# A change to a kernel

A Trainium2 kernel in raw Bass. Each change is traced through the code before it is run; then its result is given, and at the end why.

## The inputs

From the reference program:

~~~python
D_MODEL = 2048
BATCH = 1
SEQ = 512
DEPTH = 1
HEAD_DIM = 64
DIFF_HEADS = D_MODEL // 4 // (2 * HEAD_DIM)
FOX_HEADS = D_MODEL // 4 // HEAD_DIM
NSA_HEADS = D_MODEL // 2 // HEAD_DIM
NSA_GROUPS = 4
NSA_HPG = NSA_HEADS // NSA_GROUPS
CMP_BLOCK = 32
CMP_STRIDE = 16
CMP_HIDDEN = 256
SEL_BLOCK = 64
SEL_TOPK = 16
WINDOW = 512
QBLK = 128
NUM_BUCKETS = 32
MAX_DISTANCE = 128
N_GROUPS = 8
EXPERTS_PER_GROUP = 8
N_EXPERTS = N_GROUPS * EXPERTS_PER_GROUP
TOP_K_EXPERTS = 2
D_EXPERT = D_MODEL // 8
MOE_CHUNK = 128
RMS_EPS = 1e-6
NEG_INF = -1e30
SEL_FORCE = 1e4
D_IN = sum(SPLIT_SIZES)
D_MIX = DIFF_HEADS * 2 * HEAD_DIM + FOX_HEADS * HEAD_DIM + NSA_HEADS * HEAD_DIM
kernel_name = "hybrid_diff_fox_nsa_hmoe"
_drawn_inputs = setup_inputs
def setup_inputs(seed: int = 0) -> dict:
    key = jax.random.key(seed)
    ks = jax.random.split(key, 24)
    def nrm(k, shape, scale):
        return jax.random.normal(k, shape, jnp.float32) * scale
    return {
        "x": nrm(ks[0], (BATCH, SEQ, D_MODEL), 1.0),
        "ln1": 1.0 + nrm(ks[1], (DEPTH, D_MODEL), 0.02),
        "w_in": nrm(ks[2], (DEPTH, D_MODEL, D_IN), D_MODEL ** -0.5),
        "diff_lambda": nrm(ks[3], (DEPTH, 4, HEAD_DIM), 0.1),
        "diff_subln": 1.0 + nrm(ks[4], (DEPTH, 2 * HEAD_DIM), 0.02),
        "fox_bf": 1.0 + 3.0 * jax.random.uniform(ks[5], (DEPTH, FOX_HEADS), jnp.float32),
        "cmp_pos_k": nrm(ks[6], (DEPTH, CMP_BLOCK, HEAD_DIM), 0.1),
        "cmp_w1_k": nrm(ks[7], (DEPTH, CMP_BLOCK * HEAD_DIM, CMP_HIDDEN), (CMP_BLOCK * HEAD_DIM) ** -0.5),
        "cmp_w2_k": nrm(ks[8], (DEPTH, CMP_HIDDEN, HEAD_DIM), CMP_HIDDEN ** -0.5),
        "cmp_pos_v": nrm(ks[9], (DEPTH, CMP_BLOCK, HEAD_DIM), 0.1),
        "cmp_w1_v": nrm(ks[10], (DEPTH, CMP_BLOCK * HEAD_DIM, CMP_HIDDEN), (CMP_BLOCK * HEAD_DIM) ** -0.5),
        "cmp_w2_v": nrm(ks[11], (DEPTH, CMP_HIDDEN, HEAD_DIM), CMP_HIDDEN ** -0.5),
        "t5_table": nrm(ks[12], (NUM_BUCKETS, DIFF_HEADS + NSA_HEADS), 0.5),
        "w_out": nrm(ks[13], (DEPTH, D_MIX, D_MODEL), D_MIX ** -0.5),
        "ln2": 1.0 + nrm(ks[14], (DEPTH, D_MODEL), 0.02),
        "router_group_w": nrm(ks[15], (DEPTH, D_MODEL, N_GROUPS), D_MODEL ** -0.5),
        "router_group_b": nrm(ks[16], (DEPTH, N_GROUPS), 0.01),
        "router_expert_w": nrm(ks[17], (DEPTH, D_MODEL, N_EXPERTS), D_MODEL ** -0.5),
        "router_expert_b": nrm(ks[18], (DEPTH, N_EXPERTS), 0.01),
        "w_gate": nrm(ks[19], (DEPTH, N_EXPERTS, D_MODEL, D_EXPERT), D_MODEL ** -0.5),
        "w_up": nrm(ks[20], (DEPTH, N_EXPERTS, D_MODEL, D_EXPERT), D_MODEL ** -0.5),
        "w_down": nrm(ks[21], (DEPTH, N_EXPERTS, D_EXPERT, D_MODEL), D_EXPERT ** -0.5),
        "ln_f": 1.0 + nrm(ks[22], (D_MODEL,), 0.02),
    }
def setup_inputs(seed=0):
    import zlib
    import numpy as np
    out = dict(_drawn_inputs(seed))
    spreads = {}
    factors = {'diff_lambda': 8.0,
     'diff_subln': 13.616,
     'cmp_pos_k': 42.181,
     'router_group_b': 16.552,
     'router_expert_b': 27.818,
     'ln_f': 7.974,
     'cmp_w1_k': 2.998,
     'cmp_w2_k': 2.75,
     'cmp_pos_v': 4.65,
     'ln2': 5.193}
    for name, (base, spread) in spreads.items():
        noise = np.random.default_rng([zlib.crc32(name.encode()), seed]).standard_normal(out[name].shape)
        drawn = base * np.exp(spread * noise) if base else spread * noise
        out[name] = __import__('jax').numpy.asarray(drawn.astype(out[name].dtype))
    for name, factor in factors.items():
        out[name] = (out[name] * factor).astype(out[name].dtype)
    return out
~~~

## The kernel

This version passes the check below. Parts that the changes do not touch are left out, as marked.

~~~python
import math
from contextlib import ExitStack
import numpy as np
import concourse.bass as bass
from concourse import mybir
F32 = mybir.dt.float32
F32R = mybir.dt.float32r
BF16 = mybir.dt.bfloat16
I32 = mybir.dt.int32
U32 = mybir.dt.uint32
ALU = mybir.AluOpType
ACT = mybir.ActivationFunctionType
AX_X = mybir.AxisListType.X
P = 128
D = 2048
T = 512
NT = T // P
KT = D // P
HD = 64
# ... lines 20 to 33 left out
N_GROUPS = 8
PER_GROUP = 8
E_ALL = N_GROUPS * PER_GROUP
D_EXPERT = D // 8
EPS = 1e-6
# ... lines 39 to 65 left out
STEPS = {"diff": DIFF_STEPS, "fox": FOX_STEPS, "nsa": NSA_STEPS}
UNITS = 4
assert DIFF_HEADS == UNITS and FOX_HEADS == 2 * UNITS and GROUPS == UNITS
HEADS = [(kind, u) for kind in ("diff", "fox", "nsa") for u in range(UNITS)]
ALL = [(g, kind, HEADS[g][1], pr, qb) for g in range(len(HEADS)) for kind, pr, qb in STEPS[HEADS[g][0]]]
START = [[step[0] for step in ALL].index(g) for g in range(len(HEADS))] + [len(ALL)]
FOX0, NSA0 = START[UNITS], START[2 * UNITS]
LOOK = 3
# ... lines 74 to 110 left out
def fillings():
    out = [([], []) for _ in range(len(ALL))]
    for g in range(len(HEADS) - 1):
        lo, hi = max(START[g] - LOOK, 0), START[g + 1] - LOOK
        slots = [(n, half) for n in range(lo, hi) for half in range(2 if len(STEPS[HEADS[g][0]]) == NT else 1)]
# ... lines 116 to 123 left out
        slots = slots[:-1]
# ... lines 125 to 146 left out
def split_parts():
    places = [(n, half) for n in range(len(ALL)) for half in range(2)]
    begins, ends = {}, {}
    for z, (n, half) in enumerate(places):
        for tile, lo, hi, _ in FILL[n][half]:
# ... lines 152 to 156 left out
    for i in range(SPLIT_V, ALL_TILES):
        window = [z for z in range(ends[i - 2] + 1, begins[i]) if places[z][0] < NSA0 or places[z][1] == 1]
# ... lines 159 to 164 left out
CAP = 64
PASSES = T // CAP
PER = PER_GROUP
SLOTS = 6
CHUNKS = 3 * E_ALL
# ... lines 170 to 175 stand in the diff
def loads_before(n):
    return sum(slot_of(i) == slot_of(n) for i in range(n))
# ... lines 178 to 228 left out
        if not all(isinstance(x, int) for x in counts):
# ... lines 230 to 237 left out
def hybrid_block_moe_kernel(nc, x_in, ln1, w_in, diff_lambda, diff_subln, fox_bf, cmp_pos_k, cmp_w1_k,
# ... lines 239 to 241 left out
    with ExitStack() as ctx:
# ... lines 243 to 251 left out
        KB = 256
        X0, HT0, MIX0, RING0, AT0, END = 0, 32 * KB, 64 * KB, 96 * KB, 128 * KB, 188 * KB
        arena, rounded = {}, {}
        for name, a, b in (("x", X0, HT0), ("ht", HT0, MIX0), ("mix", MIX0, RING0), ("ring", RING0, AT0), ("at", AT0, END)):
            place = -(-nc.sbuf_base // 32) * 32
            arena[a, b] = sb(f"{name}_region", [P, b - a])
            rounded[a, b] = nc.alloc_sbuf_tensor_at(f"{name}_rounded", [P, b - a], F32R, offset=place)
        def region(at, *shape, memory=arena):
            n = int(np.prod(shape))
            (a, whole), = [(a, t) for (a, b), t in memory.items() if a <= at and at + n <= b]
            flat = whole[:, at - a:at - a + n]
            if len(shape) == 1:
                return flat
            names = "abcd"[:len(shape)]
            return flat.rearrange(f"p ({' '.join(names)}) -> p {' '.join(names)}",
                                  **{k: v for k, v in zip(names[1:], shape[1:])})
# ... lines 268 to 294 left out
        chunk = [region(a, D_EXPERT * KT) for a in (AT0 + 12 * KB, AT0 + 28 * KB, AT0 + 44 * KB, X0, X0 + 16 * KB, RING0)]
# ... lines 296 to 303 stand in the diff
        y_sb = region(RING0 + 24 * KB, 2, T)
        pick = region(RING0 + 28 * KB, PER * CAP, memory=rounded)
# ... lines 306 to 358 left out
        ln2_sb = tiny(KT)
        ss4 = tiny(NT)
        fms = tiny(1)
# ... lines 362 to 366 left out
        row_rstd = tiny(N_GROUPS)
# ... lines 368 to 386 left out
        top1, top2 = tops[:, 0], tops[:, 1]
        marks = region(AT0 + 7 * KB + 3 * KB // 4, 2, NT, 2 * E_ALL)
        e_log = region(RING0 + 24 * KB, NT, E_ALL)
        cand = region(RING0 + 25 * KB, NT, E_ALL)
# ... lines 391 to 394 left out
        banks = psum("banks", [P, 8, T])
        S = banks[:, 0:4, :].rearrange("p (a b) t -> p a b t", a=2)
        PT = banks[:, 4:6, :]
        O = banks[:, 6, :].rearrange("p (a b c) -> p a b c", a=2, b=2)
        PJ = banks[:, 7, :]
        acc = banks[:, 0:4, :]
        first_banks = (banks[:, 6, :], PJ, banks[:, 2, :], banks[:, 3, :])
        later_banks = (banks[:, 6, :], PT[:, 0, :], PT[:, 1, :])
        whole_banks = (banks[:, 6, :], PJ, PT[:, 0, :], PT[:, 1, :])
        def ends_all(c, g, e8):
            return isinstance(c, int) and isinstance(g, int) and (g, e8) == (N_GROUPS - 1, PER - 1)
        def begins_all(c, g):
            return isinstance(c, int) and isinstance(g, int) and g == 0
        unit0 = {FIRST[0] + 1: S[:, 0, 0, :], FIRST[0] + 2: S[:, 1, 0, :]}
        lam_tmp = sb("lam_tmp", [P, 2, HD])
        g_tmp = sb("g_tmp", [P, 6, NT, N_GROUPS])
        r_tmp = sb("r_tmp", [P, 12, NT])
        revi = sb("revi", [P, E_ALL])
# ... lines 413 to 458 left out
        g_copied, xg_in, out_landed = sem("g_copied"), [sem(f"xg_in{b}") for b in range(2)], sem("out_landed")
        split_a, split_v, own_slots, pick_ready, picked = (sem("split_a"), sem("split_v"), sem("own_slots"),
                                                           sem("pick_ready"), sem("picked"))
        xT_a, xT_v = sem("xT_a"), sem("xT_v")
        ex_in = [sem(f"ex_in{s}") for s in range(SLOTS)]
        piece_in, tail_in = [sem(f"piece_in{k}") for k in range(4)], [sem(f"tail_in{m}") for m in range(2)]
        half_down, first_spread = sem("half_down"), sem("first_spread")
# ... lines 466 to 468 left out
        y_a, y_v, spread_built, spread_done = sem("y_a"), sem("y_v"), sem("spread_built"), sem("spread_done")
        acc_added, acc_squared, f_sum, f_ms, f_root, f_rec, f_out = (
            sem("acc_added"), sem("acc_squared"), sem("f_sum"), sem("f_ms"), sem("f_root"), sem("f_rec"), sem("f_out"))
# ... lines 472 to 495 left out
        def _(sp):
            for t in range(NT):
                sp.dma_start(x_first[:, t, :], x_rows[:, t, :]).then_inc(x_in_sem[t], 16)
                if t == 0:
                    sp.dma_start(ln1_row, row_to_all(ln1, 0, D)).then_inc(ln1_in, 16)
# ... lines 501 to 592 left out
            for n in range(2, SLOTS):
                load_chunk(n)
# ... lines 595 to 600 stand in the diff
            sp.wait_ge(logits_ready, 1)
            sp.dma_start(second_up, up_rows[:, 2, :]).then_inc(once_in[1], 16)
            for n in range(SLOTS + len(ONCE), CHUNKS - 3):
                chunk_used(n)
                load_chunk(n)
                if n == 15:
                    sp.wait_ge(gu_done, 3)
                    sp.dma_start(lnf_sb, row_to_all(ln_f, 0, D)).then_inc(lnf_in, 16)
# ... lines 609 to 643 left out
        def _(pool):
# ... lines 645 to 670 left out
            def gather(c, g, i, b):
                pool.wait_ge(idx_ready, c + 1)
                pool.wait_ge(out_landed, 16 * (c * N_GROUPS + g - 1) if not isinstance(g, int) or g > 0 else 16 * N_GROUPS * c)
                fence(c, g)
                nc.gpsimd.tensor_copy(g_idx[b][:], idx_i[:, bass.ds(g, 1)]).then_inc(g_copied, 1)
                pool.wait_ge(g_copied, c * N_GROUPS + g + 1)
                fence(c, g)
                pool.indirect_dma_start(
                    xg[b], None, x2_dram, bass.IndirectOffsetOnAxis(ap=g_idx[b][:].bitcast(U32), axis=0),
                    bounds_check=T - 1, oob_is_err=False).then_inc(xg_in[b], 16)
# ... lines 681 to 706 left out
        def _(pe):
            mm = nc.tensor.matmul
# ... lines 709 to 739 left out
            def turn(n, width=P):
# ... lines 741 to 793 left out
            def scores(n):
# ... lines 795 to 801 left out
                for half in range(2):
                    rows = slice(half * HD, (half + 1) * HD)
                    cols = slice(qb * P, (qb + 1) * P)
# ... lines 805 to 812 left out
                if kind == "both":
                    W = (qb + 1) * P
                    for win in range(2):
                        for half in range(2):
                            rows = slice(half * HD, (half + 1) * HD)
# ... lines 818 to 831 left out
            def values(n):
# ... lines 833 to 846 left out
                else:
# ... lines 848 to 850 left out
                    for j, (part, kb) in enumerate(blocks):
                        for half in range(2):
                            rows = slice(half * HD, (half + 1) * HD)
                            cols = {"fox": rows, "slc": slice(0, HD), "win": slice(HD, P)}[part]
# ... lines 855 to 987 left out
            for t in range(NT):
                for i in range(t + 1):
                    ins = mm(PT[:, 1, t * E_ALL:(t + 1) * E_ALL], before_b[:] if i == t else ones_b[:],
                             chosen[:, i, :], start=i == 0, stop=i == t)
            for i in range(NT):
                ins = mm(PT[:, 0, 0:E_ALL], ones_b[:], chosen[:, i, :], start=i == 0, stop=i == NT - 1)
# ... lines 994 to 997 left out
            def pick_half(h):
                pe.wait_ge(pick_ready, 1)
                pe.wait_ge(idx_ready, 1)
                if h:
# ... lines 1002 to 1038 stand in the diff
                if isinstance(c, int):
                    n = 3 * (g * PER + e8) + kind
                    if n in ONCE:
                        pe.wait_ge(once_in[kind], 32 - 16 * kind)
                        parts = second_gate if kind == 0 else (second_up[:, 0:D], second_up[:, D:])
# ... lines 1044 to 1050 left out
            def spread_rows(c, g, e8):
                e = c * E_ALL + g * PER + e8
                pe.wait_ge(y_a, e + 1)
                if not ends_all(c, g, e8):
                    pe.wait_ge(y_v, e + 1)
                pe.wait_ge(spread_built, e + 1)
                if e8 == 0:
                    pe.wait_ge(acc_added, (c * N_GROUPS + g) * NT)
                fence(c, g)
                for m in range(2):
                    if m == 1 and ends_all(c, g, e8):
                        pe.wait_ge(y_v, e + 1)
                    for side in range(2):
                        rows = slice(side * CAP, (side + 1) * CAP)
                        ins = mm(acc[:, 2 * side + m, :], spread[e8 % 2][rows, :], y_sb[rows, m, :],
                                 start=e8 == 0, stop=e8 == PER - 1)
# ... lines 1067 to 1086 stand in the diff
                    mm(PJ[0:CAP, 0:D_EXPERT], x, gate[j], start=j == 0, stop=j == KT - 1)
                    ins = mm(PJ[CAP:2 * CAP, 0:D_EXPERT], x, up[j], start=j == 0, stop=j == KT - 1)
                ins.then_inc(gu_done, 1)
                if marks_after:
# ... lines 1091 to 1096 stand in the diff
                fence(c, g)
                for j in range(2):
# ... lines 1099 to 1102 left out
                if e8 == PER // 2 - 1 and begins_all(c, g):
                    pe.wait_ge(xT_a, 16)
                    pe.wait_ge(xT_v, 16)
# ... lines 1106 to 1109 left out
                for m in range(2):
                    if ends_all(c, g, e8):
                        pe.wait_ge(tail_in[m], 16)
                    for j in range(2):
                        for side in range(2):
                            ins = mm(PT[side * CAP:(side + 1) * CAP, m, :], hidT[:, j, :],
                                     down[:, j, (2 * side + m) * T:(2 * side + m + 1) * T],
                                     start=j == 0, stop=j == 1)
# ... lines 1118 to 1133 stand in the diff
                with pe.Fori(1, PASSES + 1) as c:
# ... lines 1135 to 1145 stand in the diff
        def _(act):
            fn = nc.scalar.activation
# ... lines 1148 to 1151 left out
            def round_tile(n):
# ... lines 1153 to 1156 left out
                fn(w_high[n % 2][:, :, 0:width], ring[n % RING][:, :, 0:width], ACT.Copy).then_inc(w_rounded, 1)
# ... lines 1158 to 1160 left out
            def round_rows(t):
                for j in range(4):
                    g = 4 * t + j
                    act.wait_ge(hT_transposed, g + 1)
                    fn(hT_high[:, 4 * j:4 * j + 4, t * P:(t + 1) * P],
                       S[:, g // 2 % 2, g % 2, :].rearrange("p (a b) -> p a b", a=4), ACT.Copy).then_inc(hT_rounded, 1)
# ... lines 1167 to 1177 left out
            def take_out(n):
                g, name, _ = COLUMNS[n]
                if name == "misc":
                    act.wait_ge(projected, n + 1)
                    fn(turning[0:MISC, :], PJ[0:MISC, :], ACT.Copy).then_inc(staged_a, 1)
# ... lines 1183 to 1187 left out
                if name == "v":
                    fn(turning, PJ[:], ACT.Copy).then_inc(staged_a, 1)
# ... lines 1190 to 1198 left out
            def take_turned(n):
# ... lines 1200 to 1203 left out
                fn(v_live[g % 3].rearrange("p t n -> p (t n)"), PJ[:], ACT.Copy).then_inc(staged_a, 1)
# ... lines 1205 to 1209 left out
            fn(strip_sb[0:T5_HEADS, :], Oflat[0:T5_HEADS, 0:STRIP], ACT.Copy, scale=-1.0).then_inc(strip_copied, 1)
# ... lines 1211 to 1218 left out
            fn(fg[:].rearrange("p t n -> p (t n)"), PJ[:, 0:NT * MISC], ACT.Copy).then_inc(staged_a, 1)
            act.wait_ge(staged_a, 2)
            fn(gates, fg[:, :, FOX_HEADS:], ACT.Exp, scale=-1.0).then_inc(g_exp, 1)
# ... lines 1222 to 1225 left out
            fn(fz[:, 1], fz[:, 1], ACT.Exp, scale=-1.0).then_inc(f_exp, 1)
# ... lines 1227 to 1237 left out
            fn(negc_sb[0:FOX_HEADS, :], PT[0:FOX_HEADS, 1, :], ACT.Copy, scale=-1.0).then_inc(cum_copied_a, 1)
            act.wait_ge(gelu_in, 1)
            fn(gl_a, gl_a, ACT.Tanh, scale=math.sqrt(2 / math.pi)).then_inc(gelu_tanh, 1)
# ... lines 1241 to 1264 left out
            def copy_pT(n):
# ... lines 1266 to 1268 left out
                fn(cmp_pT if kind == "cmp" else pT[:, 0, 0:w], PT[:, 0, 0:w], ACT.Copy).then_inc(pT_copied_a, 1)
# ... lines 1270 to 1276 left out
            def out_copy(n):
                g, kind, u, pr, qb = ALL[n]
                cols = slice(qb * P, (qb + 1) * P)
# ... lines 1280 to 1289 left out
            def round_mix(c):
                act.wait_ge(out_done, OUTS[START[4 * c] if c < 3 else ALL_STEPS])
                fn(mixT_high_r[:, 4 * c:4 * c + 4, :], mixT[:, 4 * c:4 * c + 4, :], ACT.Copy).then_inc(mix_high, 1)
# ... lines 1293 to 1313 left out
            for u, bank in enumerate((PT[:, 0, :], PT[:, 1, :], PJ[:], Oflat)):
                act.wait_ge(diff_turned, u + 1)
                fn(mixT_high_r[:, u, :], bank, ACT.Copy).then_inc(diff_high, 1)
# ... lines 1317 to 1343 left out
            fn(g_tmp[:, 1], g_tmp[:, 0], ACT.Exp).then_inc(g_exped, 1)
# ... lines 1345 to 1364 stand in the diff
                    act.wait_ge(acc_added, done * NT + (n + 1))
                    fn(squared2[:, q, :], xg[b][:, q * T:(q + 1) * T], ACT.Square, accum_out=ss4[:, q:q + 1]).then_inc(acc_squared, 1)
                act.wait_ge(f_ms, done + 1)
                fn(fms, fms, ACT.Sqrt).then_inc(f_root, 1)
            def expert(c, g, e8):
                e = c * E_ALL + g * PER + e8
                act.wait_ge(gu_done, e + 1)
                act.wait_ge(hid_done, e)
                fn(silu[0:CAP, :], PJ[0:CAP, 0:D_EXPERT], ACT.Silu).then_inc(silu_done, 1)
                if e8 == PER // 2 - 1 and begins_all(c, g):
                    copy_half(1)
                if ends_all(c, g, e8):
# ... lines 1377 to 1391 stand in the diff
            act.wait_ge(e_diff, 1)
# ... lines 1393 to 1399 stand in the diff
                with act.Fori(1, PASSES + 1) as c:
                    act.wait_ge(idx_ready, c + 1)
# ... lines 1402 to 1414 stand in the diff
        def _(dve):
# ... lines 1416 to 1420 left out
            def inverse_rms(t, count):
                v.tensor_scalar(ss[:, t:t + 1], ss[:, t:t + 1], 1.0 / D, EPS, ALU.mult, ALU.add).then_inc(ms_ready, 1)
                dve.wait_ge(root_ready, count)
                return v.reciprocal(rstd[:, t:t + 1], ss[:, t:t + 1])
            def low_rows(t):
                for j in range(4):
                    g = 4 * t + j
                    dve.wait_ge(hT_rounded, g + 1)
                    cols = (slice(None), slice(4 * j, 4 * j + 4), slice(t * P, (t + 1) * P))
                    v.tensor_tensor(hT_low[cols], S[:, g // 2 % 2, g % 2, :].rearrange("p (a b) -> p a b", a=4),
                                    hT_high[cols].bitcast(F32), ALU.subtract).then_inc(hT_copied, 1)
# ... lines 1432 to 1443 left out
            v.tensor_reduce(lam2, lam_tmp[:], AX_X, ALU.add).then_inc(lam_ready, 1)
# ... lines 1445 to 1462 left out
            v.scalar_tensor_tensor(fz[:, 2], fz[:, 0], 0.0, fz[:, 1], ALU.min, ALU.subtract).then_inc(logf_ready, 1)
# ... lines 1464 to 1510 left out
            def row_max(n):
# ... lines 1512 to 1521 left out
                if kind == "cmp":
# ... lines 1523 to 1525 left out
                    v.tensor_tensor(sc, sc, bcast(cmx, 3, CMP_PAD), ALU.subtract).then_inc(max_ready, 1)
                    return
                if kind == "fox":
# ... lines 1529 to 1536 left out
                    v.tensor_reduce(nmx[:, par, :], S[:, par, :, 0:W], AX_X, ALU.max, negate=True).then_inc(max_ready, 1)
# ... lines 1538 to 1619 left out
            def add_part(n):
# ... lines 1621 to 1626 left out
                xs = x_sb[:, t, m * T:(m + 1) * T]
                v.tensor_tensor(xs, xs, PJ[:], ALU.add).then_inc(part_added, 1)
# ... lines 1629 to 1631 left out
            for n in range(ALL_STEPS):
# ... lines 1633 to 1646 left out
                if n == NSA0 - 1:
                    v.tensor_scalar(dss, dss, 1.0 / (2 * HD), EPS, ALU.mult, ALU.add).then_inc(ms_ready, 1)
# ... lines 1649 to 1661 left out
            def add_out(m, t):
                dve.wait_ge(wo_ready, NT * m + t + 1)
                xs = x_sb[:, t, m * T:(m + 1) * T]
                v.tensor_tensor(xs, xs, S[:, t // 2, t % 2, :], ALU.add).then_inc(wo_added, 1)
            for m in range(NT):
                if m == NT - 2:
                    dve.wait_ge(rw_in, 32)
                    v.tensor_tensor(rw_sb, rw_sb, bcast(ln2_sb, 2, N_GROUPS + E_ALL), ALU.mult).then_inc(rw_ready, 1)
                for t in range(NT):
                    add_out(m, t)
            for t in range(NT):
                dve.wait_ge(row2_sum, NT * (NT - 1) + t + 1)
                link(v.tensor_reduce(ss[:, t:t + 1], ss2[:, t:t + 1, :], AX_X, ALU.add))
                v.tensor_scalar(ss[:, t:t + 1], ss[:, t:t + 1], 1.0 / D, EPS, ALU.mult, ALU.add).then_inc(ms_ready, 1)
# ... lines 1676 to 1678 left out
            R = N_GROUPS + E_ALL
            link(v.tensor_tensor(logits, PJ[:, 0:NT * R].rearrange("p (t r) -> p t r", t=NT), bcast(rstd, 2, R), ALU.mult))
# ... lines 1681 to 1694 stand in the diff
            v.tensor_tensor(placed[:, :, N_GROUPS:], g_hot, bcast(rstd, 2, N_GROUPS), ALU.mult)
            link(v.tensor_scalar(g_tmp[:, 4], g_hot, -2.0 * NEG, NEG, ALU.mult, ALU.add))
            link(v.tensor_tensor(e_log.rearrange("p t (g e) -> p t g e", g=N_GROUPS),
                                 e_all.rearrange("p t (g e) -> p t g e", g=N_GROUPS),
                                 bcast(g_tmp[:, 4], 3, PER_GROUP), ALU.min))
            dve.wait_ge(cums_ready, 1)
            link(v.tensor_tensor(g_tmp[:, 5], g_hot, acc[:, 3, 0:NT * N_GROUPS].rearrange("p (t g) -> p t g", t=NT), ALU.mult))
# ... lines 1702 to 1715 stand in the diff
            def split_low(c, g, i, b, q):
# ... lines 1717 to 1725 stand in the diff
                dve.wait_ge(own_slots, done + 1)
                v.tensor_tensor(pick.rearrange("p (e s) -> p e s", e=PER), bcast(iota, 1, PER), bcast(group_slots, 2, CAP),
# ... lines 1728 to 1731 left out
            link(v.tensor_scalar(slot_of_row, acc[:, 0, 0:E_ALL], -1.0, None, ALU.add))
            build_pick(0, 0)
            for q in range(4):
                split_low(0, 0, 0, 0, q)
            def copy_picked(c, g, first):
# ... lines 1737 to 1749 stand in the diff
            link(v.tensor_reduce(rank_f[:], cand2, AX_X, ALU.add))
            v.tensor_tensor(slot_hot, bcast(bcast(iota, 1, NT), 1, 2), bcast(rank_f[:], 3, CAP), ALU.is_equal)
            dve.wait_ge(g_exped, 1)
            link(v.tensor_reduce(g_sum, g_tmp[:, 1], AX_X, ALU.add))
# ... lines 1754 to 1762 left out
            link(v.tensor_reduce(p_g[:, 0:1], PT[:, 0, 0:E_ALL], AX_X, ALU.max))
            link(v.scalar_tensor_tensor(p_g[:, 0:1], p_g[:, 1:2], -float(P - CAP), p_g[:, 0:1], ALU.add, ALU.max))
            v.tensor_copy(most_i[:], p_g[:, 0:1]).then_inc(most_ready, 1)
            def take_marks(c):
# ... lines 1767 to 1777 stand in the diff
                dve.wait_ge(silu_done, e + 1)
                dve.wait_ge(hid_transposed, e)
                v.tensor_tensor(hid[0:CAP, :], silu[0:CAP, :], PJ[CAP:2 * CAP, 0:D_EXPERT], ALU.mult).then_inc(hid_done, 1)
                if e8 == PER // 2 - 1 and begins_all(c, g):
                    copy_half(1)
# ... lines 1783 to 1802 stand in the diff
                v.reciprocal(frstd, fms).then_inc(f_rec, 1)
                if begins_all(c, g):
                    dve.wait_ge(lnf_in, 16)
                dve.wait_ge(f_rec, done + 1)
# ... lines 1807 to 1814 stand in the diff
                    if not final and e8 in (5, 6):
                        for q in range(2 * e8 - 10, 2 * e8 - 8):
# ... lines 1817 to 1824 stand in the diff
            dve.wait_ge(most_ready, 1)
            most = dve.value_load(most_i[0:1, 0:1], min_val=0, max_val=T)
# ... lines 1827 to 1874 left out
~~~

## The check

Each version is built for the chip and then run in the instruction-level simulator with its race detector on. The run must end, and the outputs must be finite and agree with the reference within bounds. A version can fail by a data race, a semaphore race, a deadlock, NaN or inf, wrong values, a read of memory that it has not written, or a refusal by the build. The simulator fills memory that was never written with NaN and refuses most reads of bytes that still belong to an earlier tile. The race detector takes semaphore waits and drains, with what follows from them, as order. Queue order serves between TensorE's matmuls and transposes, except in the row-tile case below; on another engine it does not order a compute instruction's write after an earlier compute instruction's read, whatever the distance. It also counts as data races, when nothing orders them, two engines on one PSUM bank and 32-partition quadrant, reads included; two matmuls from different row tiles of one tiling mode into one bank and quadrant; and two Pool instructions in which different Q7 cores both read or both write the same 16 partitions, the cores being counted from each operand's start partition. A wait on an engine's compute instruction covers its earlier compute instructions. Most reads of SBUF or PSUM bytes last written under another tensor's name are refused, padding included.

## Change 1, to the kernel above

~~~diff
--- before.py
+++ after.py
@@ -170,6 +170,10 @@
 ONCE = (SLOTS, SLOTS + 1)
 HALF = PER // 2 * CAP
 BANK_ORDER = (0, 2, 1, 3)
+TURN4 = (0, 1, 2, 3) * 3 + (0, 2, 3, 0)
+TURN3 = (0, 1, 2) * 5 + (0,)
+def last_user(turn, j):
+    return max((i for i in range(j) if turn[i] == turn[j]), default=None)
 assert 2 * CAP == P and CHUNKS % SLOTS == 0 and PER % 2 == 0
 def slot_of(n):
     return None if n in ONCE else n if n < SLOTS else (n - len(ONCE)) % SLOTS
@@ -296,8 +300,8 @@
         xT = region(HT0, 2, KT, HALF)
         second_up = region(HT0 + 16 * KB, KT * D_EXPERT)
         xg = [region(MIX0 + 8 * KB * b, D) for b in range(2)]
-        hi = region(MIX0 + 16 * KB, KT, P, memory=rounded)
-        lo = region(MIX0 + 24 * KB, KT, P, memory=rounded)
+        hi = region(MIX0 + 16 * KB, D, memory=rounded)
+        lo = region(MIX0 + 24 * KB, D, memory=rounded)
         squared2 = region(MIX0 + 16 * KB, NT, T, memory=rounded)
         lnf_sb = region(RING0 + 16 * KB, D)
         second_gate = (xg[1], lnf_sb)
@@ -595,6 +599,7 @@
             sp.wait_ge(x2_stored, 16 * NT)
             sp.wait_ge(x2_transposed, 4 * NT)
             sp.wait_ge(row2_sum, NT * NT)
+            sp.wait_ge(xg_in[0], 16)
             for k in range(2):
                 half = slice(k * KT // 2 * D_EXPERT, (k + 1) * KT // 2 * D_EXPERT)
                 sp.dma_start(second_gate[k], gate_rows[:, 2, half]).then_inc(once_in[0], 16)
@@ -1002,37 +1007,34 @@
                     pe.wait_ge(gu_done, 3)
                     pe.wait_ge(y_a, 3)
                     pe.wait_ge(y_v, 3)
-                place = first_banks if h == 0 else later_banks
-                n = len(place)
+                place, turn = (first_banks, TURN4) if h == 0 else (later_banks, TURN3)
+                pe.wait_ge(split_a, 4)
+                pe.wait_ge(split_v, 4)
                 for j in range(KT):
-                    if h == 0 and j % 4 == 0:
-                        pe.wait_ge(split_a, j // 4 + 1)
-                        pe.wait_ge(split_v, j // 4 + 1)
-                    if j >= n:
-                        pe.wait_ge(xT_v if (j - n) % 2 else xT_a, h * 8 + (j - n) // 2 + 1)
+                    i = last_user(turn, j)
+                    if i is not None:
+                        pe.wait_ge(xT_v if i % 2 else xT_a, h * 8 + i // 2 + 1)
                     slots = pick[:, h * HALF:(h + 1) * HALF]
-                    mm(place[j % n][:, 0:HALF], hi[:, j, :], slots, start=True, stop=False)
-                    mm(place[j % n][:, 0:HALF], lo[:, j, :], slots, start=False, stop=True).then_inc(picked, 1)
-            def pick_rows(c, g, spread_at):
+                    mm(place[turn[j]][:, 0:HALF], hi[:, j:D:KT], slots, start=True, stop=False)
+                    mm(place[turn[j]][:, 0:HALF], lo[:, j:D:KT], slots, start=False, stop=True).then_inc(picked, 1)
+            def pick_rows(c, g, first):
                 done = c * N_GROUPS + g
-                place = first_banks if spread_at is None else whole_banks
+                place = first_banks if first else whole_banks
                 pe.wait_ge(pick_ready, done + 1)
-                if spread_at is None:
+                if first:
                     pe.wait_ge(idx_ready, c + 1)
+                pe.wait_ge(split_a, done * 4 + 4)
+                pe.wait_ge(split_v, done * 4 + 4)
                 for j in range(KT):
-                    if j % 4 == 0:
-                        pe.wait_ge(split_a, done * 4 + (j // 4 + 1))
-                        pe.wait_ge(split_v, done * 4 + (j // 4 + 1))
-                    if j == 2 and spread_at is not None:
+                    if j == 2 and not first:
                         pe.wait_ge(y_a, c * E_ALL + g * PER)
                         pe.wait_ge(y_v, c * E_ALL + g * PER)
-                    if j >= 4:
-                        pe.wait_ge(xT_v if j % 2 else xT_a, done * 8 + 8 + (j - 2) // 2)
+                    i = last_user(TURN4, j)
+                    if i is not None:
+                        pe.wait_ge(xT_v if i % 2 else xT_a, done * 8 + (8 + i // 2 + 1))
                     fence(c, g)
-                    mm(place[j % 4], hi[:, j, :], pick, start=True, stop=False)
-                    mm(place[j % 4], lo[:, j, :], pick, start=False, stop=True).then_inc(picked, 1)
-                    if j == 3 and spread_at is not None:
-                        spread_rows(c, spread_at, PER - 1)
+                    mm(place[TURN4[j]], hi[:, j:D:KT], pick, start=True, stop=False)
+                    mm(place[TURN4[j]], lo[:, j:D:KT], pick, start=False, stop=True).then_inc(picked, 1)
             def chunk_landed(c, g, e8, kind):
                 slot = (3 * e8 + kind) % SLOTS
                 before = (c - 1) * (CHUNKS // SLOTS) + g * (3 * PER // SLOTS) + (SLOT_LOADS[slot] + (3 * e8 + kind) // SLOTS)
@@ -1067,20 +1069,25 @@
                     if m == 0 and e8 == PER - 1:
                         ins.then_inc(first_spread, 1)
                 ins.then_inc(spread_done, 1)
-            def expert(c, g, e8, marks_after):
+            def expert(c, g, e8, begins, marks_after):
                 e = c * E_ALL + g * PER + e8
                 gate = chunk_landed(c, g, e8, 0)
                 up = chunk_landed(c, g, e8, 1)
-                if e8 == 0:
-                    late = 0 if begins_all(c, g) else 8
+                late = 0 if begins_all(c, g) else 8
+                if e8 == 0 and not isinstance(c, int):
                     pe.wait_ge(xT_a, (c * N_GROUPS + g) * 8 + (8 + late))
                     pe.wait_ge(xT_v, (c * N_GROUPS + g) * 8 + (8 + late))
                 if e8 == PER // 2 and begins_all(c, g):
                     pe.wait_ge(xT_a, 16)
                     pe.wait_ge(xT_v, 16)
                 pe.wait_ge(hid_done, e)
+                if e8 == 0 and isinstance(c, int):
+                    i = max(j for j in range(KT) if TURN4[j] == 1)
+                    pe.wait_ge(xT_v if i % 2 else xT_a, g * 8 + late + i // 2 + 1)
                 fence(c, g)
                 for j in range(KT):
+                    if e8 == 0 and isinstance(c, int):
+                        pe.wait_ge(xT_v if j % 2 else xT_a, g * 8 + late + j // 2 + 1)
                     if j % 4 == 0 and ends_all(c, g, e8):
                         pe.wait_ge(piece_in[j // 4], 32)
                     x = xT[:, e8 // 4, j, e8 % 4 * CAP:(e8 % 4 + 1) * CAP]
@@ -1091,6 +1098,8 @@
                     place_marks(c)
                 if e8 > 0:
                     spread_rows(c, g, e8 - 1)
+                elif not begins:
+                    spread_rows(c, g - 1, PER - 1)
                 if e8 == PER // 2 - 1 and begins_all(c, g):
                     pick_half(1)
                 pe.wait_ge(hid_done, e + 1)
@@ -1118,16 +1127,16 @@
                     if m == 0:
                         ins.then_inc(half_down, 1)
                 ins.then_inc(down_done, 1)
-            def group(c, g, final):
+            def group(c, g, begins, final):
                 for e8 in range(PER):
-                    expert(c, g, e8, isinstance(c, int) and isinstance(g, int) and g == 0 and e8 == 0)
+                    expert(c, g, e8, begins, begins_all(c, g) and e8 == 0)
                 if final:
                     spread_rows(c, g, PER - 1)
                 else:
-                    pick_rows(c, g + 1, g)
+                    pick_rows(c, g + 1, False)
             pick_half(0)
             for g in range(N_GROUPS):
-                group(0, g, g == N_GROUPS - 1)
+                group(0, g, g == 0, g == N_GROUPS - 1)
             pe.wait_ge(most_ready, 1)
             most = pe.value_load(most_i[0:1, 0:1], min_val=0, max_val=T)
             with pe.If(most > CAP):
@@ -1135,11 +1144,11 @@
                     place_rows(c)
                     place_slots(c)
                     place_marks(c)
-                    pick_rows(c, 0, None)
-                    group(c, 0, False)
+                    pick_rows(c, 0, True)
+                    group(c, 0, True, False)
                     with pe.Fori(1, N_GROUPS - 1) as g:
-                        group(c, g, False)
-                    group(c, N_GROUPS - 1, True)
+                        group(c, g, False, False)
+                    group(c, N_GROUPS - 1, False, True)
             with pe.Else():
                 pe.wait_ge(most_ready, 1)
         @block.scalar
@@ -1345,20 +1354,19 @@
             def split_high(c, g, i, b, q):
                 if q == 0:
                     act.wait_ge(xg_in[b], (c * (N_GROUPS // 2) + i) * 16 + 16)
-                rows = xg[b].rearrange("r (p k) -> r k p", k=KT)
-                fn(hi[:, 4 * q:4 * q + 4, :], rows[:, 4 * q:4 * q + 4, :], ACT.Copy,
-                   scale=row_rstd[:, bass.ds(g, 1)]).then_inc(split_a, 1)
+                cols = slice(q * T, (q + 1) * T)
+                fn(hi[:, cols], xg[b][:, cols], ACT.Copy, scale=row_rstd[:, bass.ds(g, 1)]).then_inc(split_a, 1)
             def copy_picked(c, g, first):
                 place = first_banks if first else whole_banks
                 for j in range(0, KT, 2):
                     act.wait_ge(picked, (c * N_GROUPS + g) * KT + (KT + j + 1))
-                    fn(xT[:, :, j, :], place[j % 4].rearrange("p (h s) -> p h s", h=2), ACT.Copy, scale=ln2_sb[:, j:j + 1])\
+                    fn(xT[:, :, j, :], place[TURN4[j]].rearrange("p (h s) -> p h s", h=2), ACT.Copy, scale=ln2_sb[:, j:j + 1])\
                         .then_inc(xT_a, 1)
             def copy_half(h):
-                place = first_banks if h == 0 else later_banks
+                place, turn = (first_banks, TURN4) if h == 0 else (later_banks, TURN3)
                 for j in range(0, KT, 2):
                     act.wait_ge(picked, h * KT + j + 1)
-                    fn(xT[:, h, j, :], place[j % len(place)][:, 0:HALF], ACT.Copy, scale=ln2_sb[:, j:j + 1]).then_inc(xT_a, 1)
+                    fn(xT[:, h, j, :], place[turn[j]][:, 0:HALF], ACT.Copy, scale=ln2_sb[:, j:j + 1]).then_inc(xT_a, 1)
             def square_rows(c, g, b):
                 done = c * N_GROUPS + g
                 for n, q in enumerate(BANK_ORDER):
@@ -1377,15 +1385,18 @@
                     fn(warm, ident[:, 0:1], ACT.Sqrt)
                 act.wait_ge(half_down, e + 1)
                 fn(y_sb[:, 0, :], PT[:, 0, :], ACT.Copy).then_inc(y_a, 1)
-            def group(c, g, i, b, final):
+            def group(c, g, i, b, begins, final):
                 for e8 in range(PER):
                     expert(c, g, e8)
+                    if e8 == 0 and not begins:
+                        square_rows(c, g - 1, 1 - b)
                     if not final and e8 in (5, 6):
                         for q in range(2 * e8 - 10, 2 * e8 - 8):
                             split_high(c, g + 1, i + b, 1 - b, q)
                 if not final:
                     copy_picked(c, g + 1, False)
-                square_rows(c, g, b)
+                if final:
+                    square_rows(c, g, b)
             act.wait_ge(idx_ready, 1)
             for q in range(4):
                 split_high(0, 0, 0, 0, q)
@@ -1393,7 +1404,7 @@
             fn(r_tmp[:, 4], r_tmp[:, 3], ACT.Exp).then_inc(e_exped, 1)
             copy_half(0)
             for g in range(N_GROUPS):
-                group(0, g, g // 2, g % 2, g == N_GROUPS - 1)
+                group(0, g, g // 2, g % 2, g == 0, g == N_GROUPS - 1)
             act.wait_ge(most_ready, 1)
             most = act.value_load(most_i[0:1, 0:1], min_val=0, max_val=T)
             with act.If(most > CAP):
@@ -1402,13 +1413,13 @@
                     for q in range(4):
                         split_high(c, 0, 0, 0, q)
                     copy_picked(c, 0, True)
-                    group(c, 0, 0, 0, False)
-                    group(c, 1, 0, 1, False)
+                    group(c, 0, 0, 0, True, False)
+                    group(c, 1, 0, 1, False, False)
                     with act.Fori(1, N_GROUPS // 2 - 1) as i:
                         for b in range(2):
-                            group(c, i * 2 + b, i, b, False)
-                    group(c, N_GROUPS - 2, N_GROUPS // 2 - 1, 0, False)
-                    group(c, N_GROUPS - 1, N_GROUPS // 2 - 1, 1, True)
+                            group(c, i * 2 + b, i, b, False, False)
+                    group(c, N_GROUPS - 2, N_GROUPS // 2 - 1, 0, False, False)
+                    group(c, N_GROUPS - 1, N_GROUPS // 2 - 1, 1, False, True)
             with act.Else():
                 act.wait_ge(most_ready, 1)
         @block.vector
@@ -1681,14 +1692,16 @@
             link(v.tensor_tensor(logits, logits, bcast(rb_sb, 1, NT), ALU.add))
             g_log, e_all = logits[:, :, 0:N_GROUPS], logits[:, :, N_GROUPS:]
             g_m, g_sum, g_c, d12, ex, v1, v2, one_e, p_g, c1 = [r_tmp[:, j] for j in (0, 1, 2, 3, 4, 5, 6, 7, 8, 9)]
-            def first_max(onehot, vals, best, cands, order, tmp, n):
+            def is_best(vals, best, cands, n):
                 link(v.tensor_reduce(best, vals, AX_X, ALU.max))
                 link(v.tensor_tensor(cands, vals, bcast(best, 2, n), ALU.is_equal))
+            def first_of(onehot, cands, order, tmp, n):
                 link(v.tensor_tensor(cands, cands, bcast(order, 1, NT), ALU.mult))
                 link(v.tensor_reduce(tmp, cands, AX_X, ALU.max))
                 link(v.tensor_tensor(onehot, cands, bcast(tmp, 2, n), ALU.is_equal))
             g_hot = g_tmp[:, 3]
-            first_max(g_hot, g_log, g_m, g_tmp[:, 2], revi[:, 0:N_GROUPS], g_c, N_GROUPS)
+            is_best(g_log, g_m, g_tmp[:, 2], N_GROUPS)
+            first_of(g_hot, g_tmp[:, 2], revi[:, 0:N_GROUPS], g_c, N_GROUPS)
             v.tensor_copy(group_hot[:], g_hot).then_inc(group_ready, 1)
             v.tensor_tensor(g_tmp[:, 0], g_log, bcast(g_m, 2, N_GROUPS), ALU.subtract).then_inc(g_max, 1)
             v.tensor_tensor(placed[:, :, 0:N_GROUPS], g_hot, bcast(tok_m[:], 2, N_GROUPS), ALU.mult)
@@ -1702,14 +1715,16 @@
             link(v.tensor_reduce(grank, g_tmp[:, 5], AX_X, ALU.add))
             v.tensor_tensor(row_hot, bcast(row_iota, 1, NT), bcast(grank, 2, P), ALU.is_equal).then_inc(row_hot_ready, 1)
             link(v.tensor_reduce(p_g[:, 1:2], acc[:, 3, NT * N_GROUPS:(NT + 1) * N_GROUPS], AX_X, ALU.max))
-            first_max(top1, e_log, v1, cand, revi[:], c1, E_ALL)
+            is_best(e_log, v1, cand, E_ALL)
             def take_rows(c):
                 dve.wait_ge(rows_ready2, c + 1)
                 v.tensor_copy(row_rstd, acc[:, 2, N_GROUPS:2 * N_GROUPS])
                 v.tensor_scalar(idx_i[:], acc[:, 2, 0:N_GROUPS], float(OUT_OF_RANGE), None, ALU.add).then_inc(idx_ready, 1)
             take_rows(0)
+            first_of(top1, cand, revi[:], c1, E_ALL)
             link(v.scalar_tensor_tensor(e_log, top1, NEG, e_log, ALU.mult, ALU.add))
-            first_max(top2, e_log, v2, cand, revi[:], c1, E_ALL)
+            is_best(e_log, v2, cand, E_ALL)
+            first_of(top2, cand, revi[:], c1, E_ALL)
             v.tensor_tensor(chosen[:], top1, top2, ALU.add).then_inc(chosen_ready, 1)
             v.tensor_tensor(d12, v2, v1, ALU.subtract).then_inc(e_diff, 1)
             ranks = PT[:, 1, 0:NT * E_ALL].rearrange("p (t e) -> p t e", t=NT)
@@ -1717,9 +1732,9 @@
                 if q == 0:
                     dve.wait_ge(xg_in[b], (c * (N_GROUPS // 2) + i) * 16 + 16)
                 dve.wait_ge(split_a, (c * N_GROUPS + g) * 4 + (q + 1))
-                rows = xg[b].rearrange("r (p k) -> r k p", k=KT)
-                v.scalar_tensor_tensor(lo[:, 4 * q:4 * q + 4, :], rows[:, 4 * q:4 * q + 4, :], row_rstd[:, bass.ds(g, 1)],
-                                       hi[:, 4 * q:4 * q + 4, :].bitcast(F32), ALU.mult, ALU.subtract).then_inc(split_v, 1)
+                cols = slice(q * T, (q + 1) * T)
+                v.scalar_tensor_tensor(lo[:, cols], xg[b][:, cols], row_rstd[:, bass.ds(g, 1)], hi[:, cols].bitcast(F32),
+                                       ALU.mult, ALU.subtract).then_inc(split_v, 1)
             def build_pick(c, g):
                 done = c * N_GROUPS + g
                 v.tensor_copy(group_slots, slot_of_row[:, bass.ds(g * PER, PER)]).then_inc(own_slots, 1)
@@ -1737,13 +1752,13 @@
                 place = first_banks if first else whole_banks
                 for j in range(1, KT, 2):
                     dve.wait_ge(picked, (c * N_GROUPS + g) * KT + (KT + j + 1))
-                    v.tensor_scalar(xT[:, :, j, :], place[j % 4].rearrange("p (h s) -> p h s", h=2), ln2_sb[:, j:j + 1], None,
+                    v.tensor_scalar(xT[:, :, j, :], place[TURN4[j]].rearrange("p (h s) -> p h s", h=2), ln2_sb[:, j:j + 1], None,
                                     ALU.mult).then_inc(xT_v, 1)
             def copy_half(h):
-                place = first_banks if h == 0 else later_banks
+                place, turn = (first_banks, TURN4) if h == 0 else (later_banks, TURN3)
                 for j in range(1, KT, 2):
                     dve.wait_ge(picked, h * KT + j + 1)
-                    v.tensor_scalar(xT[:, h, j, :], place[j % len(place)][:, 0:HALF], ln2_sb[:, j:j + 1], None, ALU.mult)\
+                    v.tensor_scalar(xT[:, h, j, :], place[turn[j]][:, 0:HALF], ln2_sb[:, j:j + 1], None, ALU.mult)\
                         .then_inc(xT_v, 1)
             copy_half(0)
             link(v.tensor_tensor(cand2, tops, bcast(ranks, 1, 2), ALU.mult))
@@ -1767,11 +1782,25 @@
                 dve.wait_ge(spread_ready, c + 1)
                 link(v.tensor_scalar(row_of_slot, acc[:, 1, 0:E_ALL], -1.0, None, ALU.add))
                 link(v.tensor_copy(weight_of_slot, acc[:, 1, E_ALL:2 * E_ALL]))
+            def add_rows(c, g, b):
+                done = c * N_GROUPS + g
+                dve.wait_ge(first_spread, done + 1)
+                for q in BANK_ORDER:
+                    if q == BANK_ORDER[2]:
+                        dve.wait_ge(spread_done, done * PER + PER)
+                    xs = xg[b][:, q * T:(q + 1) * T]
+                    v.tensor_tensor(xs, xs, acc[:, q, :], ALU.add).then_inc(acc_added, 1)
+            def sum_rows(c, g):
+                done = c * N_GROUPS + g
+                dve.wait_ge(acc_squared, done * NT + NT)
+                v.tensor_reduce(fms, ss4, AX_X, ALU.add).then_inc(f_sum, 1)
+                dve.wait_ge(f_sum, done + 1)
+                v.tensor_scalar(fms, fms, 1.0 / D, EPS, ALU.mult, ALU.add).then_inc(f_ms, 1)
             def build_spread(c, g, e8):
                 at = bass.ds(g * PER + e8, 1)
                 v.tensor_scalar(spread[e8 % 2], row_iota, row_of_slot[:, at], weight_of_slot[:, at],
                                 ALU.is_equal, ALU.mult).then_inc(spread_built, 1)
-            def expert(c, g, e8, marks_after):
+            def expert(c, g, e8, b, begins, marks_after):
                 e = c * E_ALL + g * PER + e8
                 if marks_after:
                     take_marks(c)
@@ -1783,20 +1812,12 @@
                 dve.wait_ge(hid_transposed, e + 1)
                 v.tensor_copy(hidT, PJ[:, D_EXPERT:D_EXPERT + 2 * CAP].rearrange("p (a b) -> p a b", a=2)).then_inc(hidT_done, 1)
                 build_spread(c, g, e8)
+                if e8 == 0 and not begins:
+                    add_rows(c, g - 1, 1 - b)
                 dve.wait_ge(down_done, e + 1)
                 v.tensor_copy(y_sb[:, 1, :], PT[:, 1, :]).then_inc(y_v, 1)
-            def add_acc(c, g, b):
-                done = c * N_GROUPS + g
-                dve.wait_ge(first_spread, done + 1)
-                for q in BANK_ORDER:
-                    if q == BANK_ORDER[2]:
-                        dve.wait_ge(spread_done, done * PER + PER)
-                    xs = xg[b][:, q * T:(q + 1) * T]
-                    v.tensor_tensor(xs, xs, acc[:, q, :], ALU.add).then_inc(acc_added, 1)
-                dve.wait_ge(acc_squared, done * NT + NT)
-                v.tensor_reduce(fms, ss4, AX_X, ALU.add).then_inc(f_sum, 1)
-                dve.wait_ge(f_sum, done + 1)
-                v.tensor_scalar(fms, fms, 1.0 / D, EPS, ALU.mult, ALU.add).then_inc(f_ms, 1)
+                if e8 == 0 and not begins:
+                    sum_rows(c, g - 1)
             def last_norm(c, g, b):
                 done = c * N_GROUPS + g
                 dve.wait_ge(f_root, done + 1)
@@ -1807,8 +1828,8 @@
                 v.scalar_tensor_tensor(xg[b], xg[b], frstd, lnf_sb, ALU.mult, ALU.mult).then_inc(f_out, 1)
             def group(c, g, i, b, final, begins):
                 for e8 in range(PER):
-                    expert(c, g, e8, begins and isinstance(c, int) and e8 == 0)
-                    if e8 == 0 and not begins:
+                    expert(c, g, e8, b, begins, begins_all(c, g) and e8 == 0)
+                    if e8 == 1 and not begins:
                         last_norm(c, g - 1, 1 - b)
                     if not final and e8 == 4:
                         build_pick(c, g + 1)
@@ -1817,8 +1838,9 @@
                             split_low(c, g + 1, i + b, 1 - b, q)
                 if not final:
                     copy_picked(c, g + 1, False)
-                add_acc(c, g, b)
-                if final:
+                else:
+                    add_rows(c, g, b)
+                    sum_rows(c, g)
                     last_norm(c, g, b)
             for g in range(N_GROUPS):
                 group(0, g, g // 2, g % 2, g == N_GROUPS - 1, g == 0)
~~~

### Trace

1. Hunks in order.
- TURN4, TURN3 and `last_user` are added: bank turn tables for 16 picks.
- `hi` and `lo` become flat [P, 2048] at the same addresses and size.
- SP gains `wait_ge(xg_in[0], 16)` before the `second_gate` loads.
- PE `pick_half` and `pick_rows` take all four split waits first, use turn tables, and read `hi[:, j:D:KT]`. The spread inside `pick_rows` is gone.
- PE `expert` waits on xT per j for static c. For e8 = 0 and not `begins` it calls `spread_rows(c, g - 1, PER - 1)`.
- ACT splits by column quarter, uses turn tables, and moves `square_rows` behind expert 0 of the next group.
- DVE splits `first_max` in two, moves part of it behind `take_rows(0)`, splits quarters like ACT, and splits `add_acc` into `add_rows` and `sum_rows` inside expert 0. `last_norm` moves to e8 == 1.

2. Does the new layout keep the data? Old `hi[r, k, p]` held `xg[r, 16p + k]`. New `hi[:, j:D:KT]` takes columns j, j+16, ...; for j = 15 it is 15..2047, 128 elements. Same values in the same order, and dim 0 still steps one row. The element step of 16 along the partition is far below the 16-bit field. Each pick now touches all four quarters: quarter 0 holds p = 0..31 only. So it needs four splits, and `split_a, done * 4 + 4` with its `split_v` twin precedes j = 0. For `pick_half(1)` the value 4 is already met and `hi` is intact: the next `split_high` comes at e8 = 5, behind `half_down` 6. That bears out.

3. Turn tables. TURN4 for j = 12..15 gives 0, 2, 3, 0. `last_user`: 12→8, 13→10, 14→11, 15→12. Waits without offset: j = 12 xT_a ≥ 5; j = 13 xT_a ≥ 6, copy of j = 10; j = 14 xT_v ≥ 6, copy of j = 11; j = 15 xT_a ≥ 7, copy of j = 12. Each names the copying engine, since even j is ACT and odd is DVE. Copies read `place[TURN4[j]]`. TURN3 is j % 3 throughout, with i = j - 3, as before. For group 1 the offset is 8 + 8: j = 4 waits xT_a ≥ 17, and `copy_half` twice has made 16. Right.

4. Can expert 0 start on PJ while it is read? PJ is index 1, last used by j = 9, copied by DVE: wait xT_v ≥ g*8 + late + 5. The value matches. `hid_done, e` covers the earlier hid reads. Then x for each j waits `j // 2 + 1` on its own parity before both matmuls. After j = 15 both semaphores have reached 8 for the group, so bank 6 and, in group 0, banks 2 and 3, in later groups PT, are free of the picks' copies before the marks, the spread and the down matmuls. With a register c, the full wait of 8 is kept.

5. `pick_rows` j = 2 writes PT0: waits y_a and y_v ≥ g*PER with g the next group, so expert 7's copies are done. j = 0 writes bank 6, whose last copy (j = 15) was awaited by expert 0, or in group 0 by expert 4's wait of 16. j = 1 writes PJ, whose hidT reader was finished before expert 7's down matmuls could use hidT; the printed `hidT_done` increment serves that, the PE wait being among lines left out.

6. Delayed spread, group 1. PE expert(0,1,0): gate/up, then spread_rows(0,0,7): y_a ≥ 8, y_v ≥ 8, spread_built ≥ 8, all produced in group 0. Is y_sb overwritten early? ACT writes half 0 after `half_down` 9 and DVE writes half 1 after `down_done` 9, both behind this spread on PE. Is spread[1] overwritten? Expert 0 builds spread[0]; expert 1 builds spread[1] after `hid_transposed` 10, behind the spread. spread[0] was last read by spread_rows(…,6), earlier on PE. All closed.

7. Accumulator. DVE expert 0: `add_rows(c, g - 1, 1 - b)` waits first_spread ≥ 1, then reads banks 0 and 2 while PE may write m = 1, which is banks 1 and 3. Before bank 1 it waits spread_done ≥ 8. PE writes acc next in spread_rows(0,1,0), called in expert 1, waiting acc_added ≥ 4; `add_rows` gives exactly 4. A middle group, g = 5, needs 20 and has 5 × 4. The last group does its own adds at the end, after expert 0 added group 6.

8. Does the move make a cycle? PE expert 0 needs hid_done, hidT_done for the down matmuls; DVE gives those before `add_rows`. `add_rows` needs a spread PE issued before waiting for hid_done. ACT: y_a, then acc_added 1..4, squares, then f_ms. DVE: down_done, y_v, acc_squared, f_sum, f_ms. PE's down matmuls need nothing from the squares. ACT's next silu is behind f_root, which DVE supplies before its expert 1. `last_norm` at e8 = 1 needs f_root only. No cycle.

9. Does `squared2` overwrite live `hi`? They share bytes. Group g's picks read `hi` before PE expert(g,0); ACT squares only after `half_down` of that expert, so even j = 15, for which ACT never waits by picked, is complete. DVE's read of `hi` precedes split_v, which PE awaited. At e8 = 5 ACT writes `hi` again; its square writes were confirmed through acc_squared, f_sum, f_ms.

10. Does xg survive? Gather g + 1 goes to xg[1 - b], which holds group g - 1. Its `out_landed` wait counts outputs through g - 1, and the output follows f_out from `last_norm` after expert 1. Splits at e8 = 5 wait xg_in. Later, not circular. fms: the next `sum_rows` write follows f_rec, awaited by DVE; ss4 is rewritten after ACT's f_ms wait, behind f_sum.

11. DVE routing order: `is_best` leaves cand linked; `take_rows` touches row_rstd, idx_i and bank 2 only; `first_of` then uses the intact cand. PE's first picks in banks 2 and 3 wait idx_ready, behind the bank 3 reductions. Every `first_of` step is linked. DVE reads row_rstd later behind split_a, which follows idx_ready.

12. SP's new wait: gather 0 needs idx_ready, out_landed ≥ 0 and its own index copy. Its data are the x2 stores, which SP has already awaited. The blocked loads (expert 2's weights, later chunks, lnf) feed nothing on the printed path to idx_ready. PE and Pool lines before it are left out; the printed part shows no cycle. Gather 2 is issued only once its `out_landed` wait has seen group 0's output, which follows f_out and so the splits' wait on `xg_in[0]`; its increment is thus ordered after gather 0's.

13. Register passes: `g - 1` enters only wait counts; at g = 1 it is 0. Group 0 gets begins = True on PE and ACT. DVE's call sites there are left out, but its `group` signature is unchanged.

14. Weighing: no fault found. The riskiest access is `squared2` over `hi` in the next group, closed by `act.wait_ge(half_down, e + 1)`; next is the early PJ write, closed by the wait on j = 9. What remains is the unseen lines around SP and Pool, and a strided float32r stationary operand, on which the Trainium skill does not say more. The forecast is a pass.

Verdict before the run: it passes the check (chance of passing: 84 in 100).

### Result

The version passed the check. It also gave the right result on a Trainium2 chip.

## Why change 1 passed

A near version failed with a data race:

~~~text
PsumBankConflict: PSUM bank conflict (core 0): PE WRITE(banks) and the earlier DVE READ(banks) both use PSUM bank 7, partitions 0-31, and nothing orders them: the earlier instruction is DVE instruction #1139 and engine PE is only synchronized with DVE instructions through #1138.
[cut]
~~~

From that version to this one (the hunks that bear on the fault; one other is left out):

~~~diff
--- before.py
+++ after.py
@@ -171,4 +171,8 @@
 HALF = PER // 2 * CAP
 BANK_ORDER = (0, 2, 1, 3)
+TURN4 = (0, 1, 2, 3) * 3 + (0, 2, 3, 0)
+TURN3 = (0, 1, 2) * 5 + (0,)
+def last_user(turn, j):
+    return max((i for i in range(j) if turn[i] == turn[j]), default=None)
 assert 2 * CAP == P and CHUNKS % SLOTS == 0 and PER % 2 == 0
 def slot_of(n):
@@ -1004,14 +1008,14 @@
                     pe.wait_ge(y_a, 3)
                     pe.wait_ge(y_v, 3)
-                place = first_banks if h == 0 else later_banks
-                n = len(place)
+                place, turn = (first_banks, TURN4) if h == 0 else (later_banks, TURN3)
                 pe.wait_ge(split_a, 4)
                 pe.wait_ge(split_v, 4)
                 for j in range(KT):
-                    if j >= n:
-                        pe.wait_ge(xT_v if (j - n) % 2 else xT_a, h * 8 + (j - n) // 2 + 1)
+                    i = last_user(turn, j)
+                    if i is not None:
+                        pe.wait_ge(xT_v if i % 2 else xT_a, h * 8 + i // 2 + 1)
                     slots = pick[:, h * HALF:(h + 1) * HALF]
-                    mm(place[j % n][:, 0:HALF], hi[:, j:D:KT], slots, start=True, stop=False)
-                    mm(place[j % n][:, 0:HALF], lo[:, j:D:KT], slots, start=False, stop=True).then_inc(picked, 1)
+                    mm(place[turn[j]][:, 0:HALF], hi[:, j:D:KT], slots, start=True, stop=False)
+                    mm(place[turn[j]][:, 0:HALF], lo[:, j:D:KT], slots, start=False, stop=True).then_inc(picked, 1)
             def pick_rows(c, g, first):
                 done = c * N_GROUPS + g
@@ -1026,9 +1030,10 @@
                         pe.wait_ge(y_a, c * E_ALL + g * PER)
                         pe.wait_ge(y_v, c * E_ALL + g * PER)
-                    if j >= 4:
-                        pe.wait_ge(xT_v if j % 2 else xT_a, done * 8 + 8 + (j - 2) // 2)
+                    i = last_user(TURN4, j)
+                    if i is not None:
+                        pe.wait_ge(xT_v if i % 2 else xT_a, done * 8 + (8 + i // 2 + 1))
                     fence(c, g)
-                    mm(place[j % 4], hi[:, j:D:KT], pick, start=True, stop=False)
-                    mm(place[j % 4], lo[:, j:D:KT], pick, start=False, stop=True).then_inc(picked, 1)
+                    mm(place[TURN4[j]], hi[:, j:D:KT], pick, start=True, stop=False)
+                    mm(place[TURN4[j]], lo[:, j:D:KT], pick, start=False, stop=True).then_inc(picked, 1)
             def chunk_landed(c, g, e8, kind):
                 slot = (3 * e8 + kind) % SLOTS
@@ -1077,4 +1082,7 @@
                     pe.wait_ge(xT_v, 16)
                 pe.wait_ge(hid_done, e)
+                if e8 == 0 and isinstance(c, int):
+                    i = max(j for j in range(KT) if TURN4[j] == 1)
+                    pe.wait_ge(xT_v if i % 2 else xT_a, g * 8 + late + i // 2 + 1)
                 fence(c, g)
                 for j in range(KT):
@@ -1745,11 +1753,11 @@
                 for j in range(1, KT, 2):
                     dve.wait_ge(picked, (c * N_GROUPS + g) * KT + (KT + j + 1))
-                    v.tensor_scalar(xT[:, :, j, :], place[j % 4].rearrange("p (h s) -> p h s", h=2), ln2_sb[:, j:j + 1], None,
+                    v.tensor_scalar(xT[:, :, j, :], place[TURN4[j]].rearrange("p (h s) -> p h s", h=2), ln2_sb[:, j:j + 1], None,
                                     ALU.mult).then_inc(xT_v, 1)
             def copy_half(h):
-                place = first_banks if h == 0 else later_banks
+                place, turn = (first_banks, TURN4) if h == 0 else (later_banks, TURN3)
                 for j in range(1, KT, 2):
                     dve.wait_ge(picked, h * KT + j + 1)
-                    v.tensor_scalar(xT[:, h, j, :], place[j % len(place)][:, 0:HALF], ln2_sb[:, j:j + 1], None, ALU.mult)\
+                    v.tensor_scalar(xT[:, h, j, :], place[turn[j]][:, 0:HALF], ln2_sb[:, j:j + 1], None, ALU.mult)\
                         .then_inc(xT_v, 1)
             copy_half(0)
~~~

The easiest place to break is the start of a group's expert 0. With `isinstance(c, int)` the gate and up matmuls no longer wait for all eight xT copies on each side before they start; each j waits for its own copy. The first one writes PJ (bank 7), which is also `place[1]` of the picks.

In the near version the turn was `j % 4`, so j = 13 was the last user of PJ, read by DVE's seventh copy. At j = 15 PE had waited only for `xT_v` 6, the copy of j = 11, and the first gate matmul asked only for the first `xT_a` copy. That fits the message: DVE #1139 reads bank 7 while PE is synchronized through #1138. #1139 is likely the j = 13 copy, in group 0.

Here `TURN4` ends `(0, 2, 3, 0)`, so PJ's last user is j = 9, the fifth DVE copy. The pick at j = 14 already waits for `xT_v` 6. The line `pe.wait_ge(xT_v if i % 2 else xT_a, g * 8 + late + i // 2 + 1)` also asks for 5. The order is thus held twice; the explicit wait is covered by the pick's wait. The rule, two engines on one bank and quadrant need an order, stands in the check, the message and the Trainium skill's PSUM page.

The trace in hindsight. The forecast was right. Step 4 decided it: PJ's last user j = 9, `xT_v` at `g*8 + late + 5`. Step 3's wait at j = 14, `xT_v` 6, already covers that copy, a link the trace did not draw. Two sentences of step 8 are false, though neither changes the verdict. `f_root` does not come from DVE: ACT raises it itself with the Sqrt in `square_rows`, and what DVE supplies before its expert 1 is `f_ms`. And `last_norm` does not need `f_root` only: for group 0 it also waits for `lnf_in`, which SP's load of `lnf_sb` raises. The other steps hold against the printed code. The recounted values 5, 6, 6 and 7 for j = 12 to 15, 17 for group 1, and `acc_added` 4 and 20 agree with the code. Step 14 ranked `squared2` over `hi` above the early PJ write; the near run shows the PJ write is a place that did break. Steps 5, 12 and 13 leaned partly on left-out lines (the `hidT_done` wait, the path to `idx_ready`, DVE's register-pass calls). The pass and the chip result settle those doubts for the paths that ran, and the strided `hi` operand too.

To carry over. When a full wait before a matmul group is split into per-operand waits, check the bank that the first matmul writes: find its last reader in the turn order and recount whether a wait before that matmul reaches that reader's increment.
